# A change to a kernel

A Trainium2 kernel in raw Bass. Each change is traced through the code before it is run; then its result is given, and at the end why.

## The inputs

From the reference program:

~~~python
D_MODEL = 1024
BATCH = 1
SEQ = 128
DEPTH = 2
DEC_BATCH = 1
DEC_SEQ = 512
PAST_LEN = 128
GRID_W = 64
N_SSM_LAYERS = (DEPTH + 1) // 2
N_ATTN_LAYERS = DEPTH // 2
EPS = 1e-6
F_FLOOR = 1e-30
SSD_D_INNER = D_MODEL
SSD_HEAD_DIM = 64
SSD_HEADS = SSD_D_INNER // SSD_HEAD_DIM
SSD_GROUPS = 2
SSD_HPG = SSD_HEADS // SSD_GROUPS
SSD_STATE = 128
SSD_XBC = SSD_D_INNER + 2 * SSD_GROUPS * SSD_STATE
SSD_CONV = 3
SSD_CHUNK = 128
HG_D = D_MODEL
HG_HEAD_DIM = 128
HG_HEADS = HG_D // HG_HEAD_DIM
HG_CHUNK = 32
SSM_IN = SSD_D_INNER + SSD_XBC + 2 * SSD_HEADS + 5 * HG_D
ATTN_HEADS = 16
ATTN_KV_HEADS = 4
ATTN_GROUP = ATTN_HEADS // ATTN_KV_HEADS
ATTN_HEAD_DIM = D_MODEL // ATTN_HEADS
ATTN_IN = (ATTN_HEADS + 2 * ATTN_KV_HEADS) * ATTN_HEAD_DIM
ATTN_BLOCK = 128
ROPE_THETA = 10000.0
FFN_DIM = 2816
FFN_CONV = 3
kernel_name = 'hybrid_ssd_hgrn2_gqa_diffusion_step'
~~~

The reference program's inputs, by name, type and shape:

~~~text
x_prompt: float32 [1, 128, 1024]
x_sample: float32 [1, 512, 1024]
cache_k: float32 [1, 1, 4, 128, 64]
cache_v: float32 [1, 1, 4, 128, 64]
state_ssd: float32 [1, 1, 2, 16, 64, 128]
state_hgrn: float32 [1, 1, 2, 8, 128, 128]
c: float32 [1, 1024]
c_ctx: float32 [1024]
ada_w: float32 [2, 1024, 6144]
ada_b: float32 [2, 6144]
norm_g: float32 [2, 4, 1024]
ssm_w_in: float32 [1, 1024, 7712]
ssd_conv_w: float32 [1, 3, 1536]
ssd_conv_b: float32 [1, 1536]
ssd_dt_bias: float32 [1, 2, 16]
ssd_a_log: float32 [1, 2, 16]
ssd_d: float32 [1, 16]
ssd_norm_g: float32 [1, 1024]
hg_lb_logits: float32 [2, 1, 1024]
hg_norm_g: float32 [1, 1024]
ssm_w_out: float32 [1, 2048, 1024]
attn_w_qkv: float32 [1, 1024, 1536]
attn_q_norm: float32 [1, 64]
attn_k_norm: float32 [1, 64]
attn_w_out: float32 [1, 1024, 1024]
ffn_w_up: float32 [2, 1024, 5632]
ffn_conv_w: float32 [2, 3, 5632]
ffn_conv_b: float32 [2, 5632]
ffn_w_down: float32 [2, 2816, 1024]
~~~

## The kernel

This version passes the check below. Parts that the changes do not touch are left out, as marked.

~~~python
from contextlib import ExitStack
import numpy as np
import concourse.bass as bass
from concourse import mybir
F32 = mybir.dt.float32
F32R = mybir.dt.float32r
U8 = mybir.dt.uint8
ALU = mybir.AluOpType
ACT = mybir.ActivationFunctionType
AX_X = mybir.AxisListType.X
P = 128
D_MODEL = 1024
KT = D_MODEL // P
SAMPLE, PROMPT = 512, 128
NT = SAMPLE + PROMPT
HALF = NT // 2
SEQS = ((0, SAMPLE, 1), (SAMPLE, NT, 0))
TT = NT // P
# ... lines 19 to 25 left out
ATTN_HEADS, KV_HEADS, HD = 16, 4, 64
# ... lines 27 to 50 left out
IDENT, ONES, GT, LT, LE, GE, BD64, ROT = range(8)
# ... lines 52 to 107 left out
FIRST_OF = {}
# ... lines 109 to 127 left out
        before = slot_before(s)
# ... lines 129 to 149 left out
def ada_steps(t):
    for r, (a, b) in ADA_WINDOWS.items():
        if a <= t < b:
            middle, short = a + 3, b - a < KT
            first = r * KT + (t - a) + (1 if short and t > middle else 0)
            return [first, first + 1] if short and t == middle else [first]
    return []
K_TILES = KV_HEADS * HD // P
N_HEAD_TILES = K_TILES + ATTN_HEADS * HD // P
NORMS = [8] + [1] * 8 + [8] + [1] * N_HEAD_TILES
N_ADALN0, N_HG, N_SSD, N_QK = 0, 1, 9, 10
POOLED = (N_SSD,)
NORM_BASE = [sum(NORMS[:i]) for i in range(len(NORMS) + 1)]
# ... lines 163 to 182 left out
def hybrid_step(nc, x, x_tok, cond_small, consts, masks8, rope, s_ssd, s_hg, cache_k, cache_v, wstream, wada,
                y_out, k_out, v_out, ssd_out, hg_out):
    yssd_dram = nc.dram_tensor("yssd_scratch", [P, KT * NT], F32).ap()
    with ExitStack() as ctx:
        def sb(name, shape, dt=F32, stack=ctx):
            return stack.enter_context(nc.sbuf_tensor(name, shape, dt))
# ... lines 189 to 199 left out
        with ExitStack() as ph:
            av = sb("av", [P, TT, KV_HEADS * HD], F32, ph)
        hl = sb("hl", [P, KT, NT], F32R)
# ... lines 203 to 207 left out
        rt, rb = rtb[:, 0:NT], rtb[:, NT:2 * NT]
# ... lines 209 to 212 left out
        wk = sb("wk", [P, 4, NT + 4])
        cm = sb("cm", [P, 8, P])
# ... lines 215 to 281 left out
        with ExitStack() as ph:
            aq = sb("aq", [P, 8, NT], F32, ph)
            ak = sb("ak", [P, KV_HEADS, NT + P], F32, ph)
        cs = adaring[:, 0:2 * SAMPLE].rearrange("p (a t) -> p a t", a=2)
        ck = adaring[:, 1024:1536].rearrange("p (k a n) -> p k a n", k=KV_HEADS, a=2)
        kout = adaring[:, 1536:1792].rearrange("p (k n) -> p k n", k=KV_HEADS)
# ... lines 288 to 306 left out
        ps = ctx.enter_context(nc.psum_tensor("ps", [P, 4, 512], F32))
# ... lines 308 to 344 left out
        vt_ready = sem("vt_ready")
        vt_done = sem("vt_done")
        v_done = sem("v_done")
        adabig_loaded = [sem(f"adabig_loaded{i}") for i in range(ADA_BIG)]
        rt_ready = sem("rt_ready")
# ... lines 350 to 380 left out
        tr_ready = sem("tr_ready")
        tr_done = sem("tr_done")
# ... lines 383 to 430 left out
        kv_in = sem("kv_in")
# ... lines 432 to 434 left out
        ks_done = sem("ks_done")
        rope_done = sem("rope_done")
# ... lines 437 to 471 left out
        def head_tile(j):
            return ak[:, 2 * j, 0:NT] if j < K_TILES else aq[:, j - K_TILES]
        def key_swap(r):
            return 2 * (r // 2), slice(r % 2 * HALF, (r % 2 + 1) * HALF)
        def conv_cols(a):
            return a[:, 0:SAMPLE], a[:, SAMPLE + 1:CP]
# ... lines 478 to 503 left out
        def _(sp):
            sp.dma_start(small[:], cond_small).then_inc(small_in, 16)
            sp.dma_start(cm[:], consts).then_inc(small_in, 16)
# ... lines 507 to 541 left out
        def _(pe):
            def ada_step(n):
# ... lines 544 to 549 left out
                if k == 0 and r:
                    if r == 1:
                        pe.wait_ge(rt_ready, 1)
# ... lines 553 to 562 left out
            def ada_turn(r):
                pe.wait_ge(ada_row, r + 1)
                for b in range(4):
                    last = nc.tensor.transpose(ada_bank(r)[:, b * P:(b + 1) * P], ada_row_of(r)[:, b * P:(b + 1) * P],
                                               cm[:, IDENT, :])
                last.then_inc(ada_turned, 1)
            def gemm(t, h_base=None, steps=None):
                kind, _, kts = TILES[t]
                out = tile_of(t)
                first, end = steps or (0, len(kts))
                if t >= 2 and first == 0:
                    pe.wait_ge(tile_free[t % 2], t // 2)
                for n, (s, pos, k) in list(enumerate(kts))[first:end]:
                    if n == first:
# ... lines 577 to 579 left out
                    for m, (a, w) in enumerate(((hh, whi), (hl, whi), (hh, wlo))):
                        for half in range(2):
                            last = nc.tensor.matmul(out[:, half], w[:, s % 2, pos, :],
                                                    a[:, k, half * HALF:(half + 1) * HALF],
# ... lines 584 to 593 left out
            def values_in(t, g, j):
# ... lines 595 to 600 left out
                for m in range(2):
                    k = 2 * j + m
                    for tt in range(TT):
                        for n, (a, w) in enumerate(((hh, hi), (hh, lo), (hl, hi))):
# ... lines 605 to 609 left out
            def norm(n, which=ONES):
                if n >= 1:
                    pe.wait_ge(rt_ready, n)
# ... lines 613 to 615 left out
                for i in range(count):
                    if n in POOLED:
                        src = rt
                    else:
                        pe.wait_ge(sq_ready, NORM_BASE[n] + i + 1)
                        src = sq[:, (NORM_BASE[n] + i) % 2]
                    for half in range(2):
                        last = nc.tensor.matmul(pn[:, half], cm[:, which, :], src[:, half * HALF:(half + 1) * HALF],
                                                start=i == 0, stop=i == count - 1)
                    last.then_inc(nsum_ready, 1)
            def transposes(j, jobs):
                if j >= 2:
                    pe.wait_ge(tr_done, j - 1)
# ... lines 629 to 639 stand in the diff
                last.then_inc(vt_ready, 1)
            def ssd(g, z1):
                pe.wait_ge(conv_done, 6 * (g + 1))
                pe.wait_ge(dt_ready, 1)
                j = 7 * g
                tok = lambda t: slice(t * P, (t + 1) * P)
# ... lines 646 to 649 left out
                for d in range(2):
                    a = adt[:, :, d * 16 + HPG * g:d * 16 + HPG * (g + 1)]
                    for n, m in enumerate(((GT, LT)[d], ONES)):
                        o = (2 * d + n) * TT * HPG
                        last = nc.tensor.matmul(ps[:, 2, o:o + TT * HPG].rearrange("p (t h) -> p t h", t=TT),
                                                cm[:, m, :], a, start=True, stop=True)
                last.then_inc(dsum_ready, 1)
                pe.wait_ge(mod_ready, 2)
                for n, (d, t) in enumerate(SSD_STATES):
# ... lines 659 to 662 left out
                    if d == 0 and t == PROMPT_TT:
                        pe.wait_ge(tr_done, 7 * (g + 1))
# ... lines 665 to 672 left out
                def decays(n):
# ... lines 674 to 679 left out
                    for d in range(2):
                        v = 2 * u + d
                        for bank, m, freed_by in ((0, 1 + d, ex_ready), (1, 0, exc_ready)):
                            if v:
                                pe.wait_ge(freed_by, v)
                            for part, made, r in ((0, rah_ready, rah), (1, ral_ready, ral)):
                                pe.wait_ge(made, v + 1)
                                last = nc.tensor.matmul(ps[:, bank, :], cmr[:, m, :],
# ... lines 688 to 691 left out
                for n, (t, q) in enumerate(SSD_UNITS):
# ... lines 693 to 710 left out
            def hgrn(g, t_next):
                def heads(bank, lhs, rhs, signal, start=True, stop=True):
                    for h in range(HG_SET):
                        last = nc.tensor.matmul(bank[:, h * P:(h + 1) * P], lhs(h), rhs(h), start=start and h == 0,
# ... lines 715 to 717 left out
                def diagonals(p):
                    for e, tt in enumerate(HG_WAVES[p]):
# ... lines 720 to 723 left out
                def level(p, e, i):
# ... lines 725 to 732 left out
                    elif p:
                        pe.wait_ge(lv_blocks[e], 2 * u - 1 + i)
                    elif i == 1:
                        pe.wait_ge(dg_copied[e], u + 1)
                    heads(level_bank(p, e, i), lambda h: km[:, e, h, :], lambda h: both_queries(h, tt, 1 << i), lv_ready[e])
                def turn_keys(d, tt, bank):
                    for h in range(HG_SET):
                        last = nc.tensor.transpose(bank[:, h * P:(h + 1) * P], kg[:, d, h, tt * P:(tt + 1) * P],
                                                   cm[:, IDENT, :])
# ... lines 742 to 747 left out
                def carried(d, tt, bank, signal, start=False, stop=True):
                    heads(bank, lambda h: hst[:, d, h, :], lambda h: hgq[:, HG_ROW[tt] + 1 - d, h, :], signal,
                          start=start, stop=stop)
                def chunk_state(d, tt, bank, n):
                    pe.wait_ge(kt_done, 8 * g + n + 1)
                    heads(bank, lambda h: ktok[:, d, h, :], lambda h: vtok[:, tt, h * P:(h + 1) * P], hs_ready)
# ... lines 754 to 838 left out
            def up(t, a, b, need=0):
                s = TILES[t][2][0][0]
                if a == 0:
                    pe.wait_ge(tile_free[t % 2], t // 2)
                    pe.wait_ge(wlo_ready, s + 1)
                if need:
                    pe.wait_ge(ht_ready, need)
                hi, lo = split_pair(s)
                half = a // HALF
                out = tile_of(t)[:, half, a - half * HALF:b - half * HALF]
                for k in range(KT):
                    for m, (h, w) in enumerate(((hh, hi), (hl, hi), (hh, lo))):
                        last = nc.tensor.matmul(out, w[:, k * P:(k + 1) * P], h[:, k, a:b],
                                                start=k == 0 and m == 0, stop=k == KT - 1 and m == 2)
                if b == NT:
                    last.then_inc(tile_ready, 1)
            def both(t):
                up(t, 0, HALF)
                up(t, HALF, NT)
# ... lines 858 to 866 left out
            def mat(t):
# ... lines 868 to 876 left out
                for i, ch in order:
# ... lines 878 to 883 left out
                    for m, (a, w) in enumerate(((a_hi, hi), (a_hi, lo), (a_lo, hi))):
# ... lines 885 to 895 left out
            def turned_over(n, tt):
# ... lines 897 to 901 left out
                for ft in range(KT):
                    last = nc.tensor.transpose(ps[:, 2 * (q % 2) + ft // 4, ft % 4 * P:(ft % 4 + 1) * P],
                                               yt[:, tt, ft * P:(ft + 1) * P], cm[:, IDENT, :])
                last.then_inc(tp_ready, 1)
            def gates(n):
                pe.wait_ge(gate_ready, n + 1)
                if n == 0:
                    pe.wait_ge(rt_ready, N_SSD + 1)
                elif n != 2:
                    pe.wait_ge(ht_ready, 2 * TT * n)
                for c in range(2):
                    for ft in range(KT):
                        last = nc.tensor.transpose(ps[:, 2 * c + ft // 4, ft % 4 * P:(ft % 4 + 1) * P],
                                                   scal[:, 1, ft, c:c + 1].broadcast_to([P, P]), cm[:, IDENT, :])
                    last.then_inc(gt_ready, 1)
            def open_stage(t, n):
                up(t, 0, HALF, 2 * TT * n + 6)
                up(t + 1, 0, HALF)
                turned_over(n, TT - 1)
                up(t, HALF, SAMPLE, 2 * TT * n + 8)
                up(t + 1, HALF, SAMPLE)
                up(t, SAMPLE, NT, 2 * TT * (n + 1))
                up(t + 1, SAMPLE, NT)
            def stage(name):
                for t in STAGE_TILES[name]:
                    if TILES[t][0] == "mat":
                        mat(t)
                        if name == "out" and t == FIRST_OF["mat"] + TT:
                            norm(N_SSD)
                    elif TILES[t][1][1] == 0:
# ... lines 932 to 942 left out
            for g in range(SSD_GROUPS):
                if g == 0:
# ... lines 945 to 948 left out
                    turn(0, 0, sq[:, 0])
# ... lines 950 to 969 left out
            for h in range(KT):
                if h:
                    gemm(t)
                t += 1
                if h == 0:
                    pe.wait_ge(kt_done, 16)
                    pe.wait_ge(hf_done, 4)
# ... lines 977 to 986 stand in the diff
                    norm(N_QK + i - 1, BD64)
                if i >= 2:
                    j = i - 2
                    pe.wait_ge(qk_norm, j + 1)
                    if j:
                        pe.wait_ge(rope_done, j)
                    nc.tensor.matmul(ps[:, 1, :], cm[:, ROT, :], head_tile(j)[:, 0:SAMPLE],
                                     start=True, stop=True).then_inc(rot_ready, 1)
                if 4 <= i < 4 + 2 * K_TILES:
                    r = i - 4
                    k, toks = key_swap(r)
                    pe.wait_ge(rope_done, r // 2 + 1)
                    if r:
                        pe.wait_ge(ks_done, r)
                    for a in range(2):
# ... lines 1002 to 1016 stand in the diff
                hp, b = ATT_PAIRS[p]
# ... lines 1018 to 1023 stand in the diff
                                            ak[r:r + HD, kv, k0:k0 + c1 - c0], start=True, stop=True)
                if b == PROMPT_TT:
                    for par in range(2):
                        product(par, 0, P, SAMPLE).then_inc(sc_ready, 1)
                    return
                product(0, 0, SAMPLE, 0)
# ... lines 1030 to 1032 left out
                product(0, SAMPLE, NT, NT).then_inc(sc_ready, 1)
            def att_turn(p, k):
# ... lines 1035 to 1043 left out
                for i, (par, j) in enumerate(rounds[k]):
                    last = nc.tensor.transpose(turn_bank[:, i * P:(i + 1) * P],
                                               pr(p, par)[:, j * P:(j + 1) * P], cm[:, IDENT, :])
                last.then_inc(pt_ready, 1)
            def att_pv(p, late):
                hp, b = ATT_PAIRS[p]
                kv = 2 * hp // (ATTN_HEADS // KV_HEADS)
# ... lines 1051 to 1057 left out
                    pe.wait_ge(ao_done, p)
                for j in range(3, n) if late else range(min(n, 3)):
                    for par in range(2):
                        v = tiles[par][j]
                        value = (cvt if v == TT else av[:, v])[:, kv * HD:(kv + 1) * HD]
                        last = nc.tensor.matmul(ps[HD * par:HD * (par + 1), 3, 0:P], value, pt[:, p % 2, n * par + j, :],
# ... lines 1064 to 1070 stand in the diff
                if p + 1 < NPAIR:
                    att_scores(p + 1)
                if 2 <= p < NPAIR + 2:
                    att_turn(p - 2, 1)
                if p >= 3:
                    att_pv(p - 3, False)
# ... lines 1077 to 1085 left out
        def _(act):
# ... lines 1087 to 1092 left out
            def cast(s):
# ... lines 1094 to 1097 left out
                elif before is not None:
                    act.wait_ge(tile_ready, LAST_TILE[before] + 1)
                nc.scalar.copy(split_pair(s)[0], flat(ring[:, s % RING])).then_inc(whi_ready, 1)
# ... lines 1101 to 1105 left out
            def preps(t):
                for s in PREP_AT.get(t, []):
                    cast(s)
            def squares(n, src, waits, width=D_MODEL, tiles=None):
                for i in tiles or range(NORMS[n]):
# ... lines 1111 to 1118 left out
                    nc.scalar.activation(sq[:, c % 2, 0:NT], src(i), ACT.Square,
                                         scale=float(width) ** -0.5).then_inc(sq_ready, 1)
            def root(n):
# ... lines 1122 to 1124 left out
                nc.scalar.activation(two(rt[:]), pn, ACT.Sqrt, bias=EPS).then_inc(rt_ready, 1)
            def affine(ft):
                if ft >= 4:
                    act.wait_ge(h_ready, ft - 3)
                for lo, hi, c in SEQS:
                    last = nc.scalar.activation(wk[:, ft % 4, lo:hi], xT[:, ft, lo:hi], ACT.Identity,
                                                scale=scal[:, 0, ft, c:c + 1], bias=mod_at(0, 0, ft, c))
                last.then_inc(aff_ready, 1)
            def ada_copy(r):
# ... lines 1134 to 1136 left out
                nc.scalar.copy(ada_row_of(r), ada_bank(r)).then_inc(ada_row, 1)
# ... lines 1138 to 1141 left out
            def conv_in(t, n):
# ... lines 1143 to 1145 left out
                a, b = tile_of(t)[:, 0], tile_of(t)[:, 1]
                nc.scalar.copy(wk[:, n % 2, 1:HALF + 1], a)
                nc.scalar.copy(wk[:, n % 2, HALF + 1:SAMPLE + 1], b[:, 0:SAMPLE - HALF])
                nc.scalar.copy(wk[:, n % 2, SAMPLE + 2:UP - 1], b[:, SAMPLE - HALF:]).then_inc(tile_free[t % 2], 1)
            def evac(t, dst, func=ACT.Copy, scale=1.0):
                arrived(t)
# ... lines 1152 to 1158 stand in the diff
                nc.scalar.copy(dst, ps[:, j % 2, 0:n]).then_inc(tr_done, 1)
            def ssd(g, z1):
                j = 7 * g
                if g:
                    act.wait_ge(yz_ready, 1)
                for i in range(4):
# ... lines 1165 to 1180 left out
                def step_sizes(n, d):
# ... lines 1182 to 1184 left out
                    for h in range(4):
                        c = d * 16 + HPG * g + 4 * q + h
                        last = nc.scalar.activation(rah[:, d, h], cm[:, (LE, GE)[d], :], ACT.Copy,
# ... lines 1188 to 1209 left out
            def hgrn(g):
                def opened(p):
                    for e in range(len(HG_WAVES[p])):
                        u = hg_units(e, 3 * g + p)
                        act.wait_ge(dg_ready[e], u + 1)
                        nc.scalar.copy(att[:, e, p % 2].rearrange("p h t -> p (h t)"),
                                       diagonal_bank(p, e)).then_inc(dg_copied[e], 1)
                def merge(p, i):
                    w = 1 << i
                    for e, tt in enumerate(HG_WAVES[p]):
# ... lines 1220 to 1223 left out
                        for d in range(2):
                            last = nc.scalar.copy(halves(km[:, e], w, d), halves(kg[:, d, :, tt * P:(tt + 1) * P], w, d))
                        last.then_inc(km_ready[e], 1)
                def decays(p):
                    act.wait_ge(td_ready, 3 * g + p + 1)
                    for e in range(len(HG_WAVES[p])):
                        if p:
                            act.wait_ge(qp_ready[e], hg_queries(e, 3 * g + p))
                        nc.scalar.copy(query_decays(e).rearrange("p (d n) -> p d n", d=2),
                                       view(dec[:, e], 1, [[511, 2], [2, 256]])).then_inc(qd_ready[e], 1)
                def blocks(p, i):
                    w = 1 << i
                    for e in range(len(HG_WAVES[p])):
# ... lines 1237 to 1239 left out
                        for s in range(0, P, w):
                            t = s ^ w
                            last = nc.scalar.copy(att[s:s + w, e, p % 2, :, t:t + w],
                                                  four(level_bank(p, e, i))[s:s + w, :, t:t + w])
                        last.then_inc(lv_blocks[e], 1)
                def keys_turned(n, bank):
# ... lines 1246 to 1248 left out
                    nc.scalar.copy(ktok[:, n % 2].rearrange("p h t -> p (h t)"), bank).then_inc(kt_done, 1)
                def out_copy(tt, n):
                    act.wait_ge(o_ready, 7 * g + n + 1)
                    nc.scalar.copy(out_rows(g, tt), four(o_bank[tt])).then_inc(o_copied, 1)
# ... lines 1253 to 1298 left out
            def hgrn_end(g):
                for d in range(2):
                    act.wait_ge(hs_ready, 8 * g + 7 + d)
                    nc.scalar.copy(hfin[:, d].rearrange("p h t -> p (h t)"), ps[:, 1 + 2 * d, :]).then_inc(hf_done, 1)
# ... lines 1303 to 1332 left out
            def gate_rows(n):
# ... lines 1334 to 1337 left out
                for c in range(2):
                    act.wait_ge(gt_ready, 2 * n + c + 1)
                    nc.scalar.copy(gbc[:, c], ps[:, 2 * c:2 * c + 2].rearrange("p a b -> p (a b)")).then_inc(gbc_ready, 1)
            def up_tile(t):
# ... lines 1342 to 1344 left out
                if kind == "gate":
# ... lines 1346 to 1349 left out
                    nc.scalar.activation(sq[:, 0, 0:CP], wk[:, 2 + n % 2, 0:CP], ACT.Silu).then_inc(conv_done, 1)
            def stage(name):
                n = TURN[name]
                for t in STAGE_TILES[name]:
                    kind, i, _ = TILES[t]
                    if kind != "mat":
                        preps(t)
# ... lines 1357 to 1360 left out
                    preps(t)
                    if left == 1 and tt == 0:
                        gate_rows(n)
                    if name == "out":
                        ssd_norm(t - FIRST_OF["mat"])
# ... lines 1366 to 1376 left out
            def ssd_norm(i):
# ... lines 1378 to 1382 left out
                for f in {TT + 1: (0, 1, 2), TT + 2: (3, 4, 5), TT + 3: (6, 7)}.get(i, ()):
                    act.wait_ge(ssn_ready, f + 1)
                    nc.scalar.copy(hh[:, f], xT[:, f]).then_inc(ssc_ready, 1)
# ... lines 1386 to 1403 left out
            for g in range(SSD_GROUPS):
# ... lines 1405 to 1412 left out
                for i in range(6):
# ... lines 1414 to 1419 left out
                    a, b = conv_cols(wk[:, 2 + n % 2])
                    nc.scalar.activation(dst[:, 0:SAMPLE], a, ACT.Silu)
                    nc.scalar.activation(dst[:, SAMPLE:NT], b, ACT.Silu).then_inc(conv_done, 1)
# ... lines 1423 to 1431 left out
            for g in range(2):
# ... lines 1433 to 1456 left out
                for tt in (PROMPT_TT, 0, 1, 2, 3):
                    nc.scalar.copy(vtok[:, tt], value_bank(tt)).then_inc(v_done if tt == PROMPT_TT else tile_free[tt // 2], 1)
# ... lines 1459 to 1463 left out
            for h in range(KT):
                prep(t)
                preps(t)
# ... lines 1467 to 1469 left out
                evac(t, wk[:, h % 2, 0:NT], ACT.Silu)
                root(N_HG + h)
                if h:
                    act.wait_ge(og_done, h)
                    nc.scalar.copy(hg_pair(h - 1)[0], ybuf[:, h - 1]).then_inc(hgc_ready, 1)
                t += 1
            act.wait_ge(og_done, KT)
            nc.scalar.copy(hg_pair(KT - 1)[0], ybuf[:, KT - 1]).then_inc(hgc_ready, 1)
            act.wait_ge(mod_ready, ADA_ROUNDS)
            stage("out")
            stage("ffn0")
# ... lines 1481 to 1487 stand in the diff
                    squares(N_QK + i, lambda _, dst=dst: dst, lambda _, t=t: act.wait_ge(*nt(t)), width=HD)
                else:
                    evac(t, wk[:, 2 + i - N_HEAD_TILES, 0:NT])
                if 1 <= i <= N_HEAD_TILES:
                    root(N_QK + i - 1)
                if 4 <= i < 4 + 2 * K_TILES:
                    k, toks = key_swap(i - 4)
                    act.wait_ge(ks_ready, i - 3)
# ... lines 1496 to 1508 stand in the diff
                    act.wait_ge(mx_ready, p + 1)
                    if p >= 4:
                        act.wait_ge(pt_ready, att_count(p - 3)[0])
                nc.scalar.activation(pr(p, par)[:, 0:n], scores(p, par), ACT.Exp, scale=HD ** -0.5,
                                     bias=mxs[:, p % 4, 1, par:par + 1],
                                     accum_out=mxs[:, p % 4, 2, par:par + 1]).then_inc(pe_exp, 1)
            def att_copy(p, k):
# ... lines 1516 to 1520 left out
                src, dst = turned_blocks(p, k)
                nc.scalar.copy(dst, src).then_inc(pt_done, 1)
# ... lines 1523 to 1531 left out
            for f in range(KT):
                act.wait_ge(ao_done, NPAIR)
                nc.scalar.copy(hh[:, f], ybuf[:, f]).then_inc(asc_ready, 1)
# ... lines 1535 to 1537 left out
        def _(dve):
# ... lines 1539 to 1554 left out
            def preps(t):
                for s in PREP_AT.get(t, []):
                    rest(s)
            def ada_bias(r):
# ... lines 1559 to 1561 left out
                V.tensor_tensor(mod[:, lo:hi].rearrange("p (j b) c -> p j b c", j=4),
                                ada_bank(r).rearrange("p (b j e) -> p j b e", b=4, j=4)[:, :, :, 0:2], b,
                                ALU.add).then_inc(mod_ready, 1)
            def recip(n):
                dve.wait_ge(rt_ready, n + 1)
                V.reciprocal(rb[:], rt[:]).then_inc(r_ready, 1)
                dve.wait_ge(r_ready, n + 1)
            def split(dst, src, n):
                link(V.tensor_copy(dst[0], src))
                V.tensor_tensor(dst[1], src, dst[0].bitcast(F32), ALU.subtract).then_inc(h_ready, 1)
            def adaln():
# ... lines 1573 to 1578 left out
                V.scalar_tensor_tensor(out=scal[:, 0], in0=mod[:, KT:2 * KT, :], scalar=1.0, in1=g,
                                       op0=ALU.add, op1=ALU.mult).then_inc(t_ready, 1)
                for ft in range(KT):
                    dve.wait_ge(aff_ready, ft + 1)
                    split((hh[:, ft], hl[:, ft]), wk[:, ft % 4, 0:NT], ft)
# ... lines 1584 to 1588 left out
            def gates(n):
# ... lines 1590 to 1597 left out
                if n < 3:
# ... lines 1599 to 1602 left out
                    V.scalar_tensor_tensor(out=scal[:, 0], in0=mod[:, i:i + KT, :], scalar=1.0, in1=g,
                                           op0=ALU.add, op1=ALU.mult)
            def add_half(t, tt, ch, first=False):
                y, out = yt[:, tt, ch * 512:(ch + 1) * 512], pg[:, t % 2, ch * 512:(ch + 1) * 512]
                return V.tensor_tensor(y, y, out, ALU.add)
            def new_x(n, tt):
# ... lines 1609 to 1614 left out
                V.scalar_tensor_tensor(out=xk[:, tt], in0=ygs, scalar=ss[:, q, 4:5], in1=xk[:, tt],
                                       op0=ALU.mult, op1=ALU.add).then_inc(x_ready, 1)
# ... lines 1617 to 1621 left out
            def affine_tok(n, tt):
# ... lines 1623 to 1625 left out
                for ft in range(4, KT):
                    o = q % 2 * D_MODEL + ft * P
                    last = V.tensor_scalar(wkf[:, o:o + P], ps[:, 2 * (q % 2) + 1, (ft - 4) * P:(ft - 3) * P],
                                           scal[:, 0, ft, 0:1], mod_at(layer, 3 * which, ft, 0), ALU.mult, ALU.add)
# ... lines 1630 to 1640 left out
            def mat_tile(t):
# ... lines 1642 to 1646 left out
                if left:
                    preps(t)
# ... lines 1649 to 1653 left out
                    else:
                        V.tensor_tensor(yt[:, tt], yt[:, tt], out, ALU.add).then_inc(tile_free[t % 2], 1)
                    return
                if n == 3:
                    preps(t)
# ... lines 1659 to 1665 left out
                if tt < TT - 1:
                    preps(t)
# ... lines 1668 to 1691 left out
            def pads():
                for c in (0, SAMPLE + 1, UP - 1):
                    last = V.memset(wk[:, 0:2, c:c + 1], 0.0)
                link(last)
            def conv(t, n, w, b):
                dve.wait_ge(tile_free[t % 2], t // 2 + 1)
                u, c = wk[:, n % 2], wk[:, 2 + n % 2, 0:CP]
                link(V.tensor_scalar(c, u[:, 1:CP + 1], w[1], b, ALU.mult, ALU.add))
                link(V.scalar_tensor_tensor(out=c, in0=u[:, 0:CP], scalar=w[0], in1=c, op0=ALU.mult, op1=ALU.add))
                ins = V.scalar_tensor_tensor(out=c, in0=u[:, 2:CP + 2], scalar=w[2], in1=c, op0=ALU.mult, op1=ALU.add)
# ... lines 1702 to 1704 left out
            def ssd(g, z1):
# ... lines 1706 to 1711 left out
                dve.wait_ge(tr_done, 7 * (g + 1))
                dve.wait_ge(s0_in, 16 * 2 * (g + 1))
                for i, (d, t) in enumerate(SSD_STATES):
# ... lines 1715 to 1733 left out
                    V.tensor_tensor(st[:, d, nxt], st[:, d, nxt], ps[:, 3, :], ALU.add).then_inc(st_ready, 1)
# ... lines 1735 to 1744 left out
                def add_output(n):
# ... lines 1746 to 1748 left out
                    V.tensor_tensor(y, y, ps[:, 3, 0:2 * P].rearrange("p (f t) -> p f t", f=2),
                                    ALU.add).then_inc(yu_done, 1)
# ... lines 1751 to 1810 left out
            def hgrn(g):
# ... lines 1812 to 1830 left out
                def state(d, tt, bank, n):
# ... lines 1832 to 1834 left out
                    for h in range(HG_SET):
                        last = V.scalar_tensor_tensor(out=hst[:, d, h], in0=hst[:, d, h],
                                                      scalar=tots[:, tt, 1 - d, h:h + 1],
                                                      in1=bank[:, h * P:(h + 1) * P], op0=ALU.mult, op1=ALU.add)
                    last.then_inc(hs_done, 1)
                w0, w1 = turned_bank
                for p, wave in enumerate(HG_WAVES):
# ... lines 1842 to 1875 left out
                for n, tt, bank in ((5, 3, o_bank[1]), (6, 0, ps[:, 3, :])):
                    dve.wait_ge(o_ready, 7 * g + n + 1)
                    dve.wait_ge(o_copied, 5 * g + 2)
                    V.tensor_tensor(out_rows(g, tt), out_rows(g, tt), four(bank), ALU.add).then_inc(o_added, 1)
            def up_tile(t):
# ... lines 1881 to 1893 left out
                for lo, hi, c in SEQS:
                    o = 1 - c
                    last = V.tensor_tensor(sq[:, 1, lo:hi], wk[:, 2 + n % 2, lo + o:hi + o],
# ... lines 1897 to 1901 left out
            def stage(name):
# ... lines 1903 to 1905 left out
                for t in STAGE_TILES[name]:
                    if TILES[t][0] == "mat":
                        mat_tile(t)
                        if name == "out":
                            ssd_norm(t - FIRST_OF["mat"])
                    else:
                        preps(t)
                        up_tile(t)
            def ssd_norm(i):
                if i == TT + 1:
                    recip(N_SSD)
                    dve.wait_ge(tile_ready, FIRST_OF["mat"])
# ... lines 1918 to 1930 left out
            link(V.tensor_scalar(lbt[:, 1], lbt[:, 0], -1.0, 1.0, ALU.mult, ALU.add))
# ... lines 1932 to 1937 left out
            for g in range(SSD_GROUPS):
                if g == 0:
# ... lines 1940 to 1942 left out
                    V.tensor_tensor(dtw[:, 0], raw[:, :, 0:32], par("dt_b").unsqueeze(1).broadcast_to([P, TT, 32]),
                                    ALU.add).then_inc(vt_done, 1)
                    dve.wait_ge(vt_done, 1)
# ... lines 1946 to 1948 left out
                    link(V.scalar_tensor_tensor(out=dtt[:], in0=dtw[:, 0], scalar=0.0, in1=dtw[:, 1],
                                                op0=ALU.max, op1=ALU.add))
# ... lines 1951 to 1955 left out
                    V.tensor_copy(cmr[:, 0], cm[:, ONES, :])
                    V.tensor_copy(cmr[:, 1:3], cm[:, GT:LT + 1, :])
# ... lines 1958 to 1975 left out
            for g in range(2):
# ... lines 1977 to 1979 left out
                for d in range(2):
                    for i in range(4):
# ... lines 1982 to 1984 left out
                        link(V.tensor_scalar(fg[:, d, i], fg[:, d, i], lbt[:, 1, c:c + 1], lbt[:, 0, c:c + 1],
                                             ALU.mult, ALU.add))
# ... lines 1987 to 2009 left out
            for h in range(KT):
                prep(t)
                preps(t)
# ... lines 2013 to 2017 left out
                V.scalar_tensor_tensor(out=ybuf[:, h], in0=ybuf[:, h], scalar=par("hg_g", h), in1=wk[:, h % 2, 0:NT],
# ... lines 2019 to 2024 left out
            t0 = FIRST_OF["ak"]
            def qk_finish(j):
                buf = head_tile(j)
                if j:
                    dve.wait_ge(qk_norm, j)
                recip(N_QK + j)
                V.scalar_tensor_tensor(out=buf, in0=buf, scalar=par("k_g" if j < K_TILES else "q_g"), in1=rb[:],
                                       op0=ALU.mult, op1=ALU.mult).then_inc(qk_norm, 1)
            def rope_apply(j):
                buf = head_tile(j)[:, 0:SAMPLE]
# ... lines 2035 to 2050 stand in the diff
                    last = V.reduce_max(mxs[:, p % 4, 0, par:par + 1], scores(p, par), AX_X)
                link(last)
                V.tensor_scalar(mxs[:, p % 4, 1], mxs[:, p % 4, 0], -HD ** -0.5, None, ALU.mult).then_inc(mx_ready, 1)
            def att_prob(p):
                n = P if ATT_PAIRS[p][1] == PROMPT_TT else NT
                dve.wait_ge(pe_exp, 2 * (p + 1))
                link(V.reciprocal(mxs[:, p % 4, 3], mxs[:, p % 4, 2]))
# ... lines 2058 to 2060 left out
            def att_rest(p):
                if len(att_rounds(p)) < 3:
                    return
                dve.wait_ge(pt_ready, att_count(p, 2)[0] + 1)
                src, dst = turned_blocks(p, 2)
                V.tensor_copy(dst, src).then_inc(pt_rest, 1)
            def att_evac(p):
                hp, b = ATT_PAIRS[p]
# ... lines 2069 to 2074 stand in the diff
                if p + 1 < NPAIR:
                    att_max(p + 1)
                if 2 <= p < NPAIR + 2:
                    att_rest(p - 2)
                if p >= 3:
                    att_evac(p - 3)
# ... lines 2081 to 2088 left out
        def _(pool):
            G = nc.gpsimd
            def add_squares(n):
                if n:
                    pool.wait_ge(r_ready, n)
                for i in range(NORMS[n]):
# ... lines 2095 to 2097 left out
                    if i == 0:
                        G.tensor_copy(rt[:], sq[:, c % 2, 0:NT]).then_inc(ac_ready, 1)
                    else:
                        pool.wait_ge(ac_ready, k)
                        G.tensor_tensor(rt[:], rt[:], sq[:, c % 2, 0:NT], ALU.add).then_inc(ac_ready, 1)
# ... lines 2103 to 2132 left out
            for g in range(2):
# ... lines 2134 to 2138 left out
                for p, wave in enumerate(HG_WAVES):
                    for i in range(LEVELS):
# ... lines 2141 to 2143 left out
                        for e, tt in enumerate(wave):
# ... lines 2145 to 2173 left out
            pool.wait_ge(tile_ready, FIRST_OF["ak"])
            pool.wait_ge(yg_ready, 4 * TT)
            for a in range(2):
                G.dma_start(ck[:, :, a], cache_k).then_inc(kv_in, 16)
            G.dma_start(cvt.rearrange("p (k n) -> p k n", k=KV_HEADS), cache_v).then_inc(kv_in, 16)
            G.dma_start(cs[:, 0], rope[:, 0]).then_inc(kv_in, 16)
            G.dma_start(cs[:, 1], rope[:, 1]).then_inc(kv_in, 16)
            pool.wait_ge(tr_done, 16)
# ... lines 2182 to 2187 stand in the diff
            pool.wait_ge(kv_out, 32)
T_AOUT = FIRST_OF[("mat", ("aout", 0, 0))]
MATS = [_t for _t, _x in enumerate(TILES) if _x[0] == "mat"]
def last_mat(n, tt):
    name = list(PARTS)[n]
    return FIRST_OF[("mat", (name, len(PARTS[name]) - 1, tt))]
# ... lines 2194 to 2201 left out
def constant_arrays():
# ... lines 2203 to 2210 left out
    cm = np.stack([a.astype(np.float32) for a in mats] + [rot], axis=1)
# ... lines 2212 to 2216 left out
    nf = HD // 4
    inv = np.float32(10000.0) ** (-np.arange(nf, dtype=np.float32) / np.float32(nf))
    tok = np.arange(SAMPLE)
    pos = np.stack([tok // 64, tok % 64]).astype(np.float32)
    p = np.arange(P) % HD
    ang = (pos[p // 32] * inv[p % 16][:, None]).astype(np.float32)
    rope = np.stack([np.cos(ang), np.sin(ang)], axis=1).astype(np.float32)
    return np.ascontiguousarray(cm), np.ascontiguousarray(m8), np.ascontiguousarray(rope)
# ... lines 2225 to 2229 left out
def kernel(**inputs):
# ... lines 2231 to 2233 left out
    cm, m8, rope = constant_arrays()
# ... lines 2235 to 2248 left out
    def w_of(kind, i):
# ... lines 2250 to 2260 left out
        if kind == "ak":
            return col(w_qkv, D_MODEL + P * i)
        if kind == "av":
            return col(w_qkv, D_MODEL + KV_HEADS * HD + P * i)
        raise ValueError(kind)
    def rows_of(stage, k):
        if stage == "out":
            first = D_MODEL + P * k if k < KT else P * (k - KT)
            return w_out[first:first + P]
# ... lines 2270 to 2273 left out
    for kind, i, kts in TILES:
# ... lines 2275 to 2277 left out
        elif kind == "v":
# ... lines 2279 to 2285 left out
    arrays = {
# ... lines 2287 to 2289 left out
        "consts": cm,
# ... lines 2291 to 2299 left out
    outs = {"y": (P, TT, D_MODEL), "k_new": (P, KV_HEADS, HD), "v_new": (P, KV_HEADS, HD),
# ... lines 2301 to 2312 left out
    kv = lambda a: np.ascontiguousarray(a.transpose(1, 0, 2))[None, None]
    return (np.ascontiguousarray(y[SAMPLE:])[None], np.ascontiguousarray(y[:SAMPLE])[None],
            kv(r["out_k_new"]), kv(r["out_v_new"]),
            np.ascontiguousarray(r["out_ssd_new"].transpose(1, 2, 0)).reshape(1, 1, 2, HEADS_SSD, SSD_P, P),
            np.ascontiguousarray(r["out_hg_new"].transpose(1, 2, 0, 3))[None, None])
~~~

## The check

Each version is built for the chip and then run in the instruction-level simulator with its race detector on. The run must end, and the outputs must be finite and agree with the reference within bounds. A version can fail by a data race, a semaphore race, a deadlock, NaN or inf, wrong values, a read of memory that it has not written, or a refusal by the build. The simulator fills memory that was never written with NaN and refuses most reads of bytes that still belong to an earlier tile. The race detector takes semaphore waits and drains, with what follows from them, as order. Queue order serves between TensorE's matmuls and transposes, except in the row-tile case below; on another engine it does not order a compute instruction's write after an earlier compute instruction's read, whatever the distance. It also counts as data races, when nothing orders them, two engines on one PSUM bank and 32-partition quadrant, reads included; two matmuls from different row tiles of one tiling mode into one bank and quadrant; and two Pool instructions in which different Q7 cores both read or both write the same 16 partitions, the cores being counted from each operand's start partition. A wait on an engine's compute instruction covers its earlier compute instructions. Most reads of SBUF or PSUM bytes last written under another tensor's name are refused, padding included.

## Change 1, to the kernel above

~~~diff
--- before.py
+++ after.py
@@ -629,11 +629,11 @@
                 for i, src in enumerate(jobs):
                     last = nc.tensor.transpose(ps[:, j % 2, i * P:(i + 1) * P], src, cm[:, IDENT, :])
                 last.then_inc(tr_ready, 1)
-            def turn(n, t, src):
+            def turn(n, t, src, first=0):
                 pe.wait_ge(tile_free[t % 2], t // 2 + 1)
                 if n:
                     pe.wait_ge(vt_done, n)
-                bank = ps[:, 0:2].rearrange("p a b -> p (a b)")
+                bank = ps[:, first:first + 2].rearrange("p a b -> p (a b)")
                 for tt in range(TT):
                     last = nc.tensor.transpose(bank[:, tt * P:(tt + 1) * P], src[:, tt * P:(tt + 1) * P],
                                                cm[:, IDENT, :])
@@ -977,10 +977,19 @@
                 norm(N_HG + h)
             stage("out")
             stage("ffn0")
+            def keys_turned_over(jobs):
+                for i, src in enumerate(jobs):
+                    last = nc.tensor.transpose(ps[:, 0, i * P:(i + 1) * P], src, cm[:, IDENT, :])
+                last.then_inc(tr_ready, 1)
             t = FIRST_OF["ak"]
             for i in range(N_HEAD_TILES + 2):
                 if i == 0:
                     open_stage(t, 1)
+                elif i == N_HEAD_TILES + 1:
+                    up(t + i, 0, HALF)
+                    pe.wait_ge(rt_ready, N_QK + N_HEAD_TILES)
+                    turn(1, t + i - 1, wk[:, 2], first=2)
+                    up(t + i, HALF, NT)
                 elif i >= 2:
                     both(t + i)
                 if 1 <= i <= N_HEAD_TILES:
@@ -1002,15 +1011,13 @@
                         last = nc.tensor.matmul(ps[HD * a:HD * (a + 1), 0, 0:HALF], cm[:, IDENT, HD * (1 - a):HD * (2 - a)],
                                                 ak[:, k, toks], start=True, stop=True)
                     last.then_inc(ks_ready, 1)
-            pe.wait_ge(rope_done, N_HEAD_TILES)
-            pe.wait_ge(ks_done, 2 * K_TILES)
-            for i in range(2):
-                turn(1 + i, FIRST_OF["av"] + i, wk[:, 2 + i])
-            pe.wait_ge(vt_done, 3)
-            pe.wait_ge(kv_in, 16 * 5)
-            transposes(14, [ck[:, kv].rearrange("p a b -> p (a b)") for kv in range(KV_HEADS)])
-            transposes(15, [ak[:, kv, SAMPLE:NT] for kv in range(KV_HEADS)])
-            pe.wait_ge(tr_done, 16)
+                if i == 8:
+                    pe.wait_ge(ks_done, 2 * K_TILES)
+                    pe.wait_ge(kv_in, 16 * 5)
+                    keys_turned_over([ck[:, kv].rearrange("p a b -> p (a b)") for kv in range(KV_HEADS)])
+                if i == 9:
+                    pe.wait_ge(tr_done, 15)
+                    keys_turned_over([ak[:, kv, SAMPLE:NT] for kv in range(KV_HEADS)])
             for b in range(2):
                 pe.wait_ge(tile_free[b], freed(b, T_AOUT))
             def att_scores(p):
@@ -1018,6 +1025,10 @@
                 kv = 2 * hp // (ATTN_HEADS // KV_HEADS)
                 if p >= 2:
                     pe.wait_ge(pe_exp, 2 * (p - 1))
+                if p == 1:
+                    pe.wait_ge(vt_done, 3)
+                    pe.wait_ge(tr_done, 16)
+                    pe.wait_ge(rope_done, N_HEAD_TILES)
                 def product(par, c0, c1, k0):
                     r = HD * par
                     return nc.tensor.matmul(scores(p, par)[:, c0:c1], aq[r:r + HD, hp, b * P:(b + 1) * P],
@@ -1064,7 +1075,9 @@
                                                 start=j == 0, stop=j == n - 1, skip_group_check=True)
                         if j == n - 1:
                             last.then_inc(ao_ready, 1)
+            pe.wait_ge(tr_done, 15)
             att_scores(0)
+            turn(2, FIRST_OF["av"] + 1, wk[:, 3], first=2)
             for p in range(NPAIR + 3):
                 if 2 <= p < NPAIR + 2:
                     att_turn(p - 2, 0)
@@ -1152,7 +1165,7 @@
                 nc.scalar.activation(two(dst), tile_of(t), func, scale=scale).then_inc(tile_free[t % 2], 1)
             def turned(n, dst):
                 act.wait_ge(vt_ready, n + 1)
-                bank = ps[:, 0:2].rearrange("p a b -> p (a b)")[:, 0:NT]
+                bank = ps[:, 2:4].rearrange("p a b -> p (a b)")[:, 0:NT]
                 nc.scalar.copy(dst, bank.rearrange("p (t n) -> p t n", t=TT)).then_inc(vt_done, 1)
             def tr_evac(j, dst, n):
                 act.wait_ge(tr_ready, j + 1)
@@ -1481,7 +1494,8 @@
             t0 = FIRST_OF["ak"]
             for i in range(N_HEAD_TILES + 2):
                 t = t0 + i
-                preps(t)
+                if i <= N_HEAD_TILES:
+                    preps(t)
                 if i < N_HEAD_TILES:
                     dst = head_tile(i)
                     evac(t, dst)
@@ -1496,13 +1510,16 @@
                     nc.scalar.copy(ak[0:HD, k + 1, toks], ps[0:HD, 0, 0:HALF])
                     link(nc.scalar.copy(ak[HD:P, k + 1, toks], ak[HD:P, k, toks]))
                     nc.scalar.copy(ak[HD:P, k, toks], ps[HD:P, 0, 0:HALF]).then_inc(ks_done, 1)
+                if i in (8, 9):
+                    act.wait_ge(tr_ready, 7 + i)
+                    turned_keys = ps[:, 0, :].rearrange("p (k t) -> p k t", k=KV_HEADS)
+                    if i == 8:
+                        nc.scalar.copy(ak[:, :, NT:NT + P], turned_keys).then_inc(tr_done, 1)
+                    else:
+                        nc.scalar.copy(kout[:], turned_keys[:, :, 0:HD]).then_inc(tr_done, 1)
             for i in range(2):
                 turned(1 + i, av[:, 0:TT, i * P:(i + 1) * P])
-            tr_evac_k = (ak[:, :, NT:NT + P], kout[:])
-            act.wait_ge(tr_ready, 15)
-            nc.scalar.copy(tr_evac_k[0], ps[:, 0, :].rearrange("p (k t) -> p k t", k=KV_HEADS)).then_inc(tr_done, 1)
-            act.wait_ge(tr_ready, 16)
-            nc.scalar.copy(tr_evac_k[1], ps[:, 1, :].rearrange("p (k t) -> p k t", k=KV_HEADS)[:, :, 0:HD]).then_inc(tr_done, 1)
+            preps(t0 + N_HEAD_TILES + 1)
             def att_exp(p, par):
                 n = P if ATT_PAIRS[p][1] == PROMPT_TT else NT
                 if par == 0:
@@ -2035,16 +2052,16 @@
                 dve.wait_ge(rot_ready, j + 1)
                 if j == 0:
                     dve.wait_ge(kv_in, 16 * 5)
-                V.tensor_tensor(wk[:, 0, 0:SAMPLE], ps[:, 1, :], cs[:, 1], ALU.mult)
+                turned = rt[:, 0:SAMPLE] if j == N_HEAD_TILES - 1 else wk[:, 0, 0:SAMPLE]
+                V.tensor_tensor(turned, ps[:, 1, :], cs[:, 1], ALU.mult)
                 link(V.tensor_tensor(buf, buf, cs[:, 0], ALU.mult))
-                V.tensor_tensor(buf, buf, wk[:, 0, 0:SAMPLE], ALU.add).then_inc(rope_done, 1)
-            for i in range(N_HEAD_TILES + 2):
+                V.tensor_tensor(buf, buf, turned, ALU.add).then_inc(rope_done, 1)
+            for i in range(N_HEAD_TILES + 1):
                 preps(t0 + i)
                 if 1 <= i <= N_HEAD_TILES:
                     qk_finish(i - 1)
                 if i >= 2:
                     rope_apply(i - 2)
-            dve.wait_ge(tr_done, 16)
             def att_max(p):
                 dve.wait_ge(sc_ready, 2 * (p + 1))
                 for par in range(2):
@@ -2069,6 +2086,8 @@
                 dve.wait_ge(ao_ready, 2 * (p + 1))
                 V.tensor_copy(ybuf[:, hp, b * P:(b + 1) * P], ps[:, 3, 0:P]).then_inc(ao_done, 1)
             att_max(0)
+            rope_apply(N_HEAD_TILES - 1)
+            preps(t0 + N_HEAD_TILES + 1)
             for p in range(NPAIR + 3):
                 if 1 <= p <= NPAIR:
                     att_prob(p - 1)
@@ -2182,6 +2201,7 @@
             G.dma_start(k_out, kout[:]).then_inc(kv_out, 16)
             for b in range(2):
                 pool.wait_ge(tile_free[b], freed(b, T_AOUT))
+            pool.wait_ge(vt_done, 3)
             G.dma_start(v_out, av[:, PROMPT_TT].rearrange("p (k n) -> p k n", k=KV_HEADS)).then_inc(kv_out, 16)
             gated(2)
             gated(3)
~~~

### Trace

1. Hunks in order.
 - `turn` gains `first`, a bank offset in `ps`.
 - The PE head loop gets `keys_turned_over` (bank 0, `tr_ready`). At i = 11 `turn(1, …, wk[:, 2], first=2)` goes between the halves of tile t+11. At i = 8 and 9 the key transposes are issued. The old tail is removed.
 - `att_scores` gains three waits at p = 1.
 - `att_scores(0)` comes before `turn(2, …, first=2)`.
 - ACT `turned` reads `ps[:, 2:4]`. Its loop drops the last `preps`, evacuates keys at i = 8 and 9, and runs that `preps` after `turned(2)`.
 - DVE uses `rt` as temporary for j = 9, ends its loop at i = 10, drops `tr_done` 16, and runs `rope_apply(9)` and `preps` after `att_max(0)`.
 - Pool waits `vt_done` 3 before `v_out`.

2. Constants: `K_TILES` = 2, `N_HEAD_TILES` = 10, N_QK = 10, so i runs 0..11. Tiles t+10 and t+11 are the two value tiles, going to `wk[:, 2]` and `wk[:, 3]`.

3. `turned` now always reads banks 2:4, yet `turn(0, 0, sq[:, 0])` still writes banks 0:2. Does ACT evacuate turn 0? The first `vt_done` increment is the DVE's `V.tensor_tensor(dtw[:, 0], raw[:, :, 0:32], …).then_inc(vt_done, 1)`. The count needed after `turned(1)` and `turned(2)` is 3, which matches one DVE and two ACT increments. The definition of `raw` is left out, but the count says turn 0 does not go through `turned`. The calls that remain in print are n = 1 and 2, both with `first=2`.

4. Banks 2:4 during the head loop. Swaps use bank 0 and rotations bank 1, while tiles are live in `tile_of`, so the two-bank `pn` would be banks 2:3; its line is left out. The last norm is 19. ACT's `root(19)` at i = 10 makes `rt_ready` 20, and PE runs `pe.wait_ge(rt_ready, N_QK + N_HEAD_TILES)` = 20 before `turn(1)`. Thus the last reader of `pn` has finished.
 `turn(1)` waits `tile_free` for t+10, raised by `evac(t+10, wk[:, 2])` on ACT, which precedes `root(19)`. Its operand is written.

5. Can PE at i = 11 stall for ever? ACT at i = 10 needs tile t+10 (issued by PE at i = 10) and norm 19's sum (PE, i = 10), so `rt_ready` 20 arrives. PE then issues the second half of t+11, which lets ACT `evac(t+11)` pass. The rotation for j = 9 waits `qk_norm` 10 (DVE `qk_finish(9)` at i = 10) and `rope_done` 9 (DVE `rope_apply(8)` at i = 10). Both stand inside the shortened DVE loop.

6. Key transposes. `tr_ready` stands at 14 after two SSD groups of 7. At i = 8 PE waits `ks_done` 4, whose increments come from ACT at i = 4..7. Bank 0 has then been read for the last time by the swaps, and all four `ak` rows hold their prompt columns. `kv_in` 80 covers `ck`. PE makes `tr_ready` 15; ACT waits 7 + 8 = 15, copies to `ak[:, :, NT:NT+P]`, and makes `tr_done` 15.
 At i = 9 PE waits 15 before rewriting bank 0, then ACT waits 16 and fills `kout`. The PE reads columns SAMPLE:NT, disjoint from the ACT write at NT onward. The output is 4 × 128 = 512 columns, one bank. ACT's bank 0 read and PE's rotation in bank 1 are in different banks.

7. Is `kout`, a view of `adaring`, free earlier? ACT has passed `act.wait_ge(mod_ready, ADA_ROUNDS)` before stage "out", so the ada rounds are over; the later use of `adaring` as `gbc` is covered by Pool's `pool.wait_ge(yg_ready, 4 * TT)` ahead of the `kv_in` DMAs, which PE waits for at i = 8. Columns 1536:1792 are disjoint from `ck` and `cs`. Pool still waits `tr_done` 16 before `k_out`.

8. `v_out` formerly had `av` covered by `tr_done` 16, which came after `turned`. That no longer holds, but `pool.wait_ge(vt_done, 3)` closes it. `att_pv` reads `av` too; PE passes `vt_done` 3 at `att_scores(1)`, in loop trip p = 0, well before `att_pv(0)` at p = 3. The same wait keeps `ps[:, 3]` from being rewritten under ACT's read.

9. Does `att_scores(0)` start too early? It reads `ak` cache columns (`tr_done` 15, waited) and roped keys (`ks_done` 4). Its `aq[:, hp]` has rope through j = 8, i.e. aq tiles 0..6, by `rope_done` 9. Only aq tile 7 is outstanding. `ATT_PAIRS` is left out; a first pair with hp = 7 would be needed to break it. From p = 1 on, `rope_done` 10 is waited.

10. Which banks hold the scores of pair 0? `scores` is left out. Pair 0 must avoid bank 1 (DVE `rope_apply(9)`) and 2:3 (`turn`). The 2 × 640 columns fill three banks, two pairs in flight six, plus one turn bank and `ps[:, 3]`: eight in all. The kept `tile_free` waits and the p = 1 waits on banks 0, 1 and 2 fit pair 0 in the tile banks and pair 1 in `ps[:, 0:3]`. Nothing printed contradicts it.

11. Semaphore cycle at the start of attention. PE: scores 0, then `turn(2)` waits `vt_done` 2. ACT after `evac(t+11)`: `turned(1)` makes 2; `turned(2)` waits `vt_ready` 3 from PE's `turn(2)`, makes 3; then `preps`. DVE: `att_max(0)` needs only scores 0, then `rope_apply(9)` needs `rot_ready` 10, issued earlier, and makes `rope_done` 10 before `preps`. PE's `att_scores(1)` then has all three. No ring.

12. Moved `preps(t0+11)`: could tile t+11 itself need it? `PREP_AT` is left out. `cast` waits on the tile that last used the same split buffer, and `open_stage` already interleaves two tiles, so a tile's pair is made ahead of its own trip. What t0+11 prepares is then for the aout stage, after attention. DVE `rest` waiting on ACT's cast is met after `turned(2)`, per step 11.

13. `rt` as temporary. Its last ACT write is covered by `rt_ready` 20 in `recip(19)`, and its last read by the wait on `r_ready` in the same function; PE norms read `rt` only for `POOLED`. The multiply and the add are separated by `link`, which covers the earlier multiply too. The Trainium skill says DVE program order alone does not make a read-after-write safe, and here the waited link does. If the probabilities of pair 0 lay over `rt`, ACT's `att_exp(0)` (waiting only `mx_ready` 1) would race; `pr` is left out. Leaving `wk[:, 0]` for just this tile fits pair 0 in `wk` instead. Later pairs follow `mx_ready` 2, issued after `rope_apply(9)`.

14. `wk[:, 3]` is read by PE in `turn(2)`; any ACT `att_exp` write over `wk` follows ACT's wait on `vt_ready` 3. DVE's dropped `tr_done` 16 guarded nothing DVE writes next: `mxs`, `rt` and aq tile 7 have their own waits, and `scores` come through `sc_ready`.

15. Weighing: every printed chain closes. The riskiest new access is `rope_apply(9)` reading bank 1 and writing `rt` while attention has begun; `pe.wait_ge(rope_done, N_HEAD_TILES)` at p = 1 closes the bank, leaving the placement of `scores(0)` and `pr(0)` unseen. The forecast is a pass, with a data race as the likeliest alternative.

Verdict before the run: it passes the check (chance of passing: 77 in 100).

### Result

The version passed the check. It also gave the right result on a Trainium2 chip.

## Why change 1 passed

A near version failed with a data race:

~~~text
RaceCondition: Single-core race (core 0)
WRITE(av) without proper synchronization with prior op READ(hl) which is PE instruction #8227, but this WRITE is only synchronized with PE instructions through #8225.
Prior Instruction I-10070 :  PE Matmult out=[dt.float32@pg_set+1536:[[2048, 128], [1, 320]]] in=[dt.float32r@hl_set+320:[[5120, 128], [1, 320]], dt.float32r@whi_set:[[2048, 128], [1, 128]]] start_tensor_calc=False stop_tensor_calc=False tile_size=(128, 128) tile_position=(0, 0) 
Current Instruction I-17270 : ACT TensorCopy wait:S[vt_ready]>=2 out=[dt.float32@av_set:[[1280, 128], [256, 5], [1, 128]]] in=[dt.float32@ps_set+1024:[[2048, 128], [1, 640]]]  update:S[vt_done]++1
~~~

From that version to this one:

~~~diff
--- before.py
+++ after.py
@@ -1497,6 +1497,4 @@
                 if i <= N_HEAD_TILES:
                     preps(t)
-                else:
-                    turned(1, av[:, 0:TT, 0:P])
                 if i < N_HEAD_TILES:
                     dst = head_tile(i)
@@ -1520,5 +1518,6 @@
                     else:
                         nc.scalar.copy(kout[:], turned_keys[:, :, 0:HD]).then_inc(tr_done, 1)
-            turned(2, av[:, 0:TT, P:2 * P])
+            for i in range(2):
+                turned(1 + i, av[:, 0:TT, i * P:(i + 1) * P])
             preps(t0 + N_HEAD_TILES + 1)
             def att_exp(p, par):
@@ -2054,7 +2053,8 @@
                 if j == 0:
                     dve.wait_ge(kv_in, 16 * 5)
-                V.tensor_tensor(wk[:, 0, 0:SAMPLE], ps[:, 1, :], cs[:, 1], ALU.mult)
+                turned = rt[:, 0:SAMPLE] if j == N_HEAD_TILES - 1 else wk[:, 0, 0:SAMPLE]
+                V.tensor_tensor(turned, ps[:, 1, :], cs[:, 1], ALU.mult)
                 link(V.tensor_tensor(buf, buf, cs[:, 0], ALU.mult))
-                V.tensor_tensor(buf, buf, wk[:, 0, 0:SAMPLE], ALU.add).then_inc(rope_done, 1)
+                V.tensor_tensor(buf, buf, turned, ALU.add).then_inc(rope_done, 1)
             for i in range(N_HEAD_TILES + 1):
                 preps(t0 + i)
~~~

`av` and `hl` can occupy the same SBUF: `av` is allocated in a `with ExitStack() as ph:` that closes before `hl = sb("hl", …)`. Writing `av` is therefore safe only after the last matmul that reads the bytes of `hl` that `av` covers.

The change moves `turn(1, …)` between the halves of the last value tile, so `vt_ready` 2 arrives while `up(t + i, HALF, NT)` is still to come. In the near version ACT ran `turned(1, av[:, 0:TT, 0:P])` at i = 11, before `evac` of that tile, waiting only `vt_ready` ≥ 2. The message fits: the write is covered through PE #8225. The unordered read, #8227, is at `hl_set+320`, which is k = 0 of the second half, its second product (`hl`, `hi`).

In the passing version both `turned` calls follow the head loop. They come after `evac(t, wk[:, 3, 0:NT])`, whose `arrived(t)` (body left out) very likely waits the `tile_ready` raised by `if b == NT: last.then_inc(tile_ready, 1)`. The checker's rule that a wait on an engine's compute instruction covers its earlier compute instructions, and the PSUM page's statement that matmuls complete in program order, then order every `hl` read before the write. The old code had the same order.

The `rt` edit also differs; no message concerns it (not run alone).

The trace in hindsight. The pass was reached without the risk the near run exposes: no step notes that `av` lies where `hl` lay. Step 8 considers only readers of `av`. Step 11 states the saving order, "ACT after `evac(t+11)`: `turned(1)` makes 2", but uses it only for deadlock.

Steps 9, 10, 12 and 13 rested on left-out `ATT_PAIRS`, `scores`, `PREP_AT` and `pr`. The pass settles for the simulator that pair 0's scores, early `aq` read and probabilities raise no fault, and that the late `preps` do not deadlock. Whether `wk[:, 0]` would have raced for j = 9 is not settled: the near version used it there, but its message reports the `av` race alone.

To carry over. When a change moves a write to a buffer whose allocation scope has closed, find which later buffer may hold the same bytes and check that the write waits for that buffer's last reader, not just for the data being copied in.
